# A change to a kernel

A Trainium2 kernel in Tile for eight cores. Each change is traced through the code before it is run; then its result is given, and at the end why.

## The inputs

From the reference program:

~~~python
D_MODEL = 1024
BATCH = 1
SEQ = 1024
DEPTH = 1
D_MIX = D_MODEL
GDN_HEADS = 4
GDN_DK = 128
GDN_DV = 128
MLSTM_HEADS = 4
MLSTM_DK = 128
MLSTM_DV = 128
N_DIR = 2
CONV_K = 5
CHUNK = 64
PEER_HEADS = 8
PEER_NKEYS = 128
PEER_N = PEER_NKEYS * PEER_NKEYS
PEER_DKEY = 256
PEER_TOPK = 16
PEER_BLOCK = 128
EPS = 1e-6
GDN_QK = GDN_HEADS * GDN_DK
GDN_V = GDN_HEADS * GDN_DV
ML_QK = MLSTM_HEADS * MLSTM_DK
ML_V = MLSTM_HEADS * MLSTM_DV
SPLIT_SIZES = (GDN_QK, GDN_QK, GDN_V, GDN_V, N_DIR * GDN_HEADS, N_DIR * GDN_HEADS,
               ML_QK, ML_QK, ML_V, ML_V, N_DIR * MLSTM_HEADS, N_DIR * MLSTM_HEADS)
D_IN = sum(SPLIT_SIZES)
kernel_name = "hybrid_gdn_mlstm_peer_block"
_drawn_inputs = setup_float32
def setup_float32(seed: int = 0) -> dict:
    key = jax.random.key(0)
    ks = jax.random.split(key, 20)
    f32 = jnp.float32
    nrm = lambda k, shp, sc: jax.random.normal(k, shp, f32) * sc
    dt = jnp.exp(jax.random.uniform(ks[5], (DEPTH, N_DIR, GDN_HEADS), f32,
                                    np.log(1e-3).astype(np.float32), np.log(1e-1).astype(np.float32)))
    return {
        "x": nrm(ks[0], (BATCH, SEQ, D_MODEL), 1.0),
        "norm1_g": 1.0 + nrm(ks[1], (DEPTH, D_MODEL), 0.02),
        "w_in": nrm(ks[2], (DEPTH, D_MODEL, D_IN), D_MODEL ** -0.5),
        "conv_w": nrm(ks[3], (DEPTH, 2 * GDN_QK + GDN_V, CONV_K), CONV_K ** -0.5),
        "gdn_a_log": jnp.log(jax.random.uniform(ks[4], (DEPTH, N_DIR, GDN_HEADS), f32, 1.0, 16.0)),
        "gdn_dt_bias": jnp.log(jnp.expm1(dt)),
        "gdn_norm_g": 1.0 + nrm(ks[6], (DEPTH, GDN_DV), 0.02),
        "mlstm_i_bias": nrm(ks[7], (DEPTH, N_DIR, MLSTM_HEADS), 0.1),
        "mlstm_f_bias": jax.random.uniform(ks[8], (DEPTH, N_DIR, MLSTM_HEADS), f32, 3.0, 6.0),
        "mlstm_norm_g": 1.0 + nrm(ks[9], (DEPTH, ML_V), 0.02),
        "w_out": nrm(ks[10], (DEPTH, D_MIX, D_MODEL), D_MIX ** -0.5),
        "norm2_g": 1.0 + nrm(ks[11], (DEPTH, D_MODEL), 0.02),
        "peer_wq": nrm(ks[12], (DEPTH, D_MODEL, PEER_HEADS * PEER_DKEY), D_MODEL ** -0.5),
        "peer_keys": nrm(ks[13], (DEPTH, PEER_HEADS, 2, PEER_NKEYS, PEER_DKEY // 2), (PEER_DKEY // 2) ** -0.5),
        "peer_u": nrm(ks[14], (DEPTH, PEER_N, D_MODEL), D_MODEL ** -0.5),
        "peer_v": nrm(ks[15], (DEPTH, PEER_N, D_MODEL), PEER_HEADS ** -0.5),
        "normf_g": 1.0 + nrm(ks[16], (D_MODEL,), 0.02),
    }
def setup_float32(seed=0):
    import zlib
    import numpy as np
    out = dict(_drawn_inputs(seed))
    spreads = {}
    factors = {'gdn_norm_g': 35.623,
     'mlstm_i_bias': 7.752,
     'mlstm_norm_g': 41.871,
     'normf_g': 23.404,
     'norm2_g': 16.866}
    for name, (base, spread) in spreads.items():
        noise = np.random.default_rng([zlib.crc32(name.encode()), seed]).standard_normal(out[name].shape)
        drawn = base * np.exp(spread * noise) if base else spread * noise
        out[name] = __import__('jax').numpy.asarray(drawn.astype(out[name].dtype))
    for name, factor in factors.items():
        out[name] = (out[name] * factor).astype(out[name].dtype)
    return out
def setup_inputs():
    return {k: jnp.asarray(v).astype(jnp.bfloat16) for k, v in setup_float32(0).items()}
~~~

## The kernel

This version passes the check below. Parts that the changes do not touch are left out, as marked.

~~~python
import numpy as np
import concourse.bass as bass
import concourse.tile as tile
from concourse import mybir
from concourse.kernels.custom_comms.mesh import tile_mesh_allgather_device, tile_mesh_alltoall_device
dt = mybir.dt
F32, F16, BF, I32 = dt.float32, dt.float16, dt.bfloat16, dt.int32
ALU = mybir.AluOpType
ACT = mybir.ActivationFunctionType
AX = mybir.AxisListType
GROUPS = [list(range(8))]
ALL = ("core_a", "core_b", "hbm")
EPS = 1e-6
DBG = None
def input_shard_spec():
    return {"peer_u": (None, ALL, None), "peer_v": (None, ALL, None)}
def _consts():
    i = np.arange(128)
    ident = np.eye(128)
    bd = lambda s: (i[:, None] // s == i[None, :] // s) * 1.0
    c16 = np.concatenate(
        [
# ... lines 23 to 30 left out
            np.tile(i[None, :], (128, 1)),
# ... lines 32 to 48 left out
    ci = np.concatenate([np.tile(i[None, :], (128, 1)), np.tile(np.array(codes)[None, :], (128, 1))], 1).astype(np.int32)
    return c16, c32, perm, core, ci
def kernel(tc, ins, outs):
    nc = tc.nc
    T, V, S, G, Y = nc.tensor, nc.vector, nc.scalar, nc.gpsimd, nc.sync
# ... lines 54 to 61 left out
    dd = pid % 2
    def bc(ap, n):
        return ap.unsqueeze(2).to_broadcast([ap.shape[0], ap.shape[1], n])
    def bcm(ap, n):
        return ap.unsqueeze(1).to_broadcast([ap.shape[0], n, ap.shape[1]])
    v8 = lambda ap: ap.rearrange("p (a b) -> p a b", a=8)
    def dbg(name, ap):
        if DBG is not None:
            DBG(nc, name, ap)
    win = ins["w_in"][0].rearrange("(k p) c -> p k c", p=128)
    x = ins["x"][0]
    cpool = tc.alloc_tile_pool(name="cst", bufs=1)
    c16 = cpool.tile([128, c16n.shape[1]], F16, name="c16")
    c32 = cpool.tile([128, 384], F32, name="c32")
    perm = cpool.tile([128, 128], F16, name="perm")
    core = cpool.tile([128, 16], F32, name="core")
    ci = cpool.tile([128, 178], I32, name="ci")
    id16, J16, m_bd, m_o16, m_o32, m_o64, m_sl, m_iu, iota = (c16[:, 128 * n : 128 * n + 128] for n in range(9))
    id32, tri32, one32 = (c32[:, 128 * n : 128 * n + 128] for n in range(3))
    eps = cpool.tile([128, 1], F32, name="eps")
    V.memset(eps[:], EPS)
    onesb = cpool.tile([128, 128], BF, name="onesb")
    V.memset(onesb[:], 1.0)
    rs16 = cpool.tile([128, 1], F32, name="rs16")
    ln16 = cpool.tile([128, 1], F32, name="ln16")
    V.memset(ln16[:], float(np.log(16.0)))
    lnq = cpool.tile([128, 1], F32, name="lnq")
    V.memset(lnq[:], float(-0.5 * np.log(128.0)))
    big = tc.alloc_tile_pool(name="big", bufs=1)
    UT = big.tile([128, 8, 2048], BF, name="UT")
    keysT = big.tile([128, 16, 128], BF, name="keysT", tag="kt")
    h2T = big.tile([128, 2, 8, 64], F16, name="h2T", tag="h2T")
    S.preload_act_table_set("natural_log_exp_and_others")
    pA = tc.alloc_tile_pool(name="pA", bufs=1)
    pw = tc.alloc_tile_pool(name="pw", bufs=2)
    dpool = tc.alloc_tile_pool(name="dram", bufs=1, space=bass.MemoryType.DRAM)
    ps = tc.alloc_tile_pool(name="ps", bufs=2, space=bass.MemoryType.PSUM)
    def P1():
        return ps.tile([128, 512], F32, tag="b1", name="b1", bufs=5)
    def P16():
        return ps.tile([128, 1024], F16, tag="b1", name="b1h", bufs=5)
    def Q1():
        return ps.tile([128, 512], F32, tag="bg", name="bg", bufs=3)
    def Q16():
        return ps.tile([128, 1024], F16, tag="bg", name="bgh", bufs=3)
    v4 = lambda ap: ap.rearrange("p (a b) -> p a b", a=4)
    HS = [slice(0, 512), slice(512, 1024)]
    Y.dma_start(out=perm[:], in_=permd[bass.ds(dd, 1), :, :].rearrange("a p f -> (a p) f"))
    xs = big.tile([128, 8, 1024], BF, name="xs", tag="hx")
    def ldx(j):
        Y.dma_start(out=xs[:, j, :], in_=x[bass.ds((dd * (7 - 2 * j) + j) * 128, 128), :])
    g1T = cpool.tile([128, 8], BF, name="g1T")
    OFF = [0, 512, 1024, 2064, 2576, 3088]
    Wraw = [pA.tile([128, 8, 128], BF, name=f"W{g}") for g in range(6)]
    Wg = [w[:].bitcast(F16) for w in Wraw]
    Wgt = pA.tile([128, 8, 32], BF, name="Wgt")
    Wvg = pA.tile([128, 8, 160], F16, name="Wvg")
    def ldw(g):
        Y.dma_start(out=Wraw[g][:], in_=win[:, :, bass.ds(hh * 128 + OFF[g], 128)])
    for j in range(4):
        ldx(j)
    S.dma_start(out=g1T[:], in_=ins["norm1_g"][0].rearrange("(k p) -> p k", p=128), allow_slow_non_contiguous=True)
    S.dma_start(out=core[:], in_=cored[bass.ds(pid, 1), :, :].rearrange("a p f -> (a p) f"))
# ... lines 125 to 133 left out
    cw = pA.tile([128, 3, 5], BF, name="cw")
    for g in range(3):
        Y.dma_start(out=cw[:, g, :], in_=ins["conv_w"][0][bass.ds(hh * 128 + 512 * g, 128), :])
    bia = pA.tile([128, 4, 8], BF, name="bia")
# ... lines 138 to 142 left out
    xo = pA.tile([128, 1024], BF, name="xo")
    Y.dma_start(out=xo[:], in_=x[bass.ds(pid * 128, 128), :])
    Wz8 = big.tile([128, 8, 512], BF, name="Wz0", tag="sc")
    Y.dma_start(out=Wz8[:], in_=win[:, :, 1536:2048])
    Wz9 = [pA.tile([128, 4, 512], BF, name=f"Wz1{hf}", tag=f"z{hf}") for hf in range(2)]
    for hf in range(2):
        Y.dma_start(out=Wz9[hf][:], in_=win[:, hf * 4 : hf * 4 + 4, 3600:4112])
    ngb = pA.tile([128, 640], BF, name="ngb")
# ... lines 151 to 156 left out
    ss = pA.tile([128, 9], F32, name="ss")
    rs = pA.tile([128, 9], F32, name="rs")
    def rsqrt(out, in_, scale, tmpname, bias=None):
        t = pw.tile(list(in_.shape), F32, name=tmpname, tag=tmpname)
        S.activation(t[:], in_, ACT.Ln, bias=eps[:], scale=scale)
        if bias is None:
            S.activation(out, t[:], ACT.Exp, scale=-0.5)
        else:
            S.activation(out, t[:], ACT.Exp, scale=-0.5, bias=bias)
    xTa = pA.tile([128, 8, 1024], F16, name="xT", tag="y")
    def xT(k, sl):
        return xTa[:, k, sl]
    G.tensor_tensor(Wvg[:, :, 128:160], Wgt[:], bc(g1T[:], 32), op=ALU.mult)
    G.tensor_tensor(Wvg[:, :, 0:128], Wraw[5][:], bc(g1T[:], 128), op=ALU.mult)
    va = pA.tile([128, 8, 129], F16, name="va")
    V.memset(va[:, :, 128:129], 1.0)
    gsl = pw.tile([128, 32, 8], F32, name="gsl", tag="dmn")
    for g in (1, 0, 2, 3, 4):
        G.tensor_tensor(Wg[g], Wraw[g][:], bc(g1T[:], 128), op=ALU.mult)
    for j in range(8):
        jk = pw.tile([128, 1024], BF, name="jk", tag="dif")
        xn = pw.tile([128, 1024], F16, name="xn", tag="xn")
# ... lines 179 to 184 left out
        pt = P16()
# ... lines 186 to 204 left out
    weff = pA.tile([128, 3, 5], F32, name="weff")
# ... lines 206 to 208 left out
    dg = pA.tile([128, 3, 5, 128], F16, name="dg", tag="dg")
    def taps(g):
        for tp in range(5):
            V.tensor_scalar(dg[:, g, tp, :], id16, weff[:, g, tp : tp + 1], None, op0=ALU.mult)
    def proj(P, g, n):
        p = P()
        for k in range(8):
            T.matmul(p[:], lhsT=Wg[g][:, k, :], rhs=xT(k, HS[n]), start=k == 0, stop=k == 7)
        return p
    pps, cvs = {}, {}
    def projpad(P, g, n):
        if n == 0:
            pps[g] = pA.tile([128, 1028], F16, name=f"pp{g}", tag=f"pp{g % 2}")
            G.memset(pps[g][:, 0:2], 0.0)
            G.memset(pps[g][:, 1026:1028], 0.0)
        p = proj(P, g, n)
        (V.tensor_copy if n and g == 1 else S.copy)(pps[g][:, 2 + n * 512 : 514 + n * 512], p[:])
    def convsilu(P, g, n):
        if n == 0:
            cvs[g] = pA.tile([128, 1024], F16, name=f"cv{g}")
        c, pp = cvs[g], pps[g]
        p = P()
        for tp in range(5):
            T.matmul(p[:], lhsT=dg[:, g, tp, :], rhs=pp[:, tp + n * 512 : tp + n * 512 + 512], start=tp == 0, stop=tp == 4)
        e = pw.tile([128, 512], F32, name="se", tag="se")
        S.activation(e[:], p[:], ACT.Exp, scale=-1.0)
        S.activation(e[:], e[:], ACT.Ln, bias=1.0)
        S.activation(e[:], e[:], ACT.Exp, scale=-1.0)
        V.tensor_tensor(c[:, HS[n]], p[:], e[:], op=ALU.mult)
    def l2n(P, g, n):
        hs, c = HS[n], cvs[g]
        sq = pw.tile([128, 512], BF, name="sq", tag="dif")
        V.tensor_tensor(sq[:], c[:, hs], c[:, hs], op=ALU.mult)
        rn = pw.tile([128, 512], F32, name="rn", tag="dmn")
        pn = P()
        T.matmul(pn[:], lhsT=onesb[:], rhs=sq[:], start=True, stop=True)
        S.activation(rn[:], pn[:], ACT.Ln, bias=eps[:])
        if g:
            S.activation(rn[:], rn[:], ACT.Exp, scale=-0.5)
        else:
            S.activation(rn[:], rn[:], ACT.Exp, scale=-0.5, bias=lnq[:])
        V.tensor_tensor(c[:, hs], c[:, hs], rn[:], op=ALU.mult)
    bsel = pA.tile([128, 4, 8], F32, name="bsel")
    V.tensor_tensor(bsel[:], bia[:], bcm(core[:, 2:10], 4), op=ALU.mult)
    b4 = pA.tile([128, 4], F32, name="b4")
    V.reduce_sum(b4[:], bsel[:], axis=AX.X)
    gx = pA.tile([128, 8, 4], F32, name="gx")
    V.reduce_sum(gx[:].rearrange("p a b -> p (a b)"), gsl[:], axis=AX.X)
    zg = pA.tile([128, 8, 4], F32, name="zg")
    V.tensor_scalar(zg[:, :, 0], gx[:, :, 0], b4[:, 1:2], None, op0=ALU.add)
# ... lines 259 to 261 left out
    sp = pA.tile([128, 8, 4], F32, name="sp")
# ... lines 263 to 266 left out
    ea = pA.tile([128, 1], F32, name="ea")
    S.activation(ea[:], b4[:, 0:1], ACT.Exp)
    gg = pA.tile([128, 8], F32, name="gg")
    V.tensor_scalar(gg[:], sp[:, :, 0], ea[:], -1.0, op0=ALU.mult, op1=ALU.mult)
    beta = pA.tile([128, 8], F32, name="beta")
    S.activation(beta[:], sp[:, :, 1], ACT.Exp, scale=-1.0)
    lf = pA.tile([128, 8], F32, name="lf")
    V.tensor_scalar(lf[:], sp[:, :, 3], -1.0, None, op0=ALU.mult)
    lnb = pA.tile([128, 8], F32, name="lnb")
    V.tensor_scalar(lnb[:], sp[:, :, 1], -1.0, None, op0=ALU.mult)
    nbeta = pA.tile([128, 8], F32, name="nbeta")
    V.tensor_scalar(nbeta[:], beta[:], -1.0, None, op0=ALU.mult)
    cs = pA.tile([128, 32], F32, name="cs")
    gcum, gl = cs[:, 0:8], cs[:, 8:16]
    Ebc = pA.tile([128, 1024], F16, name="Ebc")
    DT = pA.tile([128, 8, 128], F16, name="DT")
    Dm = pA.tile([128, 8, 128], F16, name="Dm")
    eg = pA.tile([128, 8], F32, name="eg")
    gt = pA.tile([128, 8], F32, name="gt")
    egl = pA.tile([128, 8], F32, name="egl")
    nbe = pA.tile([128, 8], F32, name="nbe")
    def cumul():
        pc = P1()
        T.matmul(pc[:, 0:8], lhsT=tri32, rhs=gg[:], start=True, stop=True)
        T.matmul(pc[:, 8:16], lhsT=one32, rhs=gg[:], start=True, stop=True)
        T.matmul(pc[:, 16:24], lhsT=tri32, rhs=lf[:], start=True, stop=True)
        T.matmul(pc[:, 24:32], lhsT=one32, rhs=lf[:], start=True, stop=True)
        V.tensor_copy(cs[:], pc[:, 0:32])
    def decay(n):
        h4 = slice(n * 4, n * 4 + 4)
        pgb = P1()
        for b in range(4):
            T.matmul(pgb[:, b * 128 : b * 128 + 128], lhsT=gg[:, n * 4 + b : n * 4 + b + 1].to_broadcast([128, 128]), rhs=tri32, start=True, stop=True)
        dif = pw.tile([128, 4, 128], F32, name="dif", tag="dif")
        V.tensor_tensor(dif[:], v4(pgb[:]), bc(gcum[:, h4], 128), op=ALU.subtract)
        dmn = pw.tile([128, 4, 128], F32, name="dmn", tag="dmn")
        V.tensor_scalar(dmn[:], dif[:], 0.0, None, op0=ALU.min)
        V.tensor_scalar(dif[:], dif[:], 0.0, None, op0=ALU.max)
        for b in range(4):
            S.activation(Dm[:, n * 4 + b, :], dif[:, b, :], ACT.Exp, scale=-1.0, bias=lnb[:, n * 4 + b : n * 4 + b + 1])
        V.tensor_tensor(Dm[:, h4, :], Dm[:, h4, :], bcm(m_sl, 4), op=ALU.mult)
        S.activation(Ebc[:, HS[n]], pgb[:], ACT.Exp)
        S.activation(DT[:, h4, :], dmn[:], ACT.Exp)
        G.tensor_tensor(DT[:, h4, :], DT[:, h4, :], bcm(m_iu, 4), op=ALU.mult)
    def colexp():
        S.activation(eg[:], gcum, ACT.Exp)
        S.activation(gt[:], gl, ACT.Exp)
        V.tensor_tensor(egl[:], gl, gcum, op=ALU.subtract)
        S.activation(egl[:], egl[:], ACT.Exp)
        V.tensor_tensor(nbe[:], nbeta[:], eg[:], op=ALU.mult)
    N = Dm
    QK = DT
    vb = pA.tile([128, 8, 128], F16, name="vb")
    kbe = pA.tile([128, 8, 128], F16, name="kbe")
    kd = pA.tile([128, 8, 128], F16, name="kd")
    ktv = pA.tile([128, 8, 128], F16, name="ktv")
    mq = pA.tile([128, 1024], F16, name="mq")
    mk = pA.tile([128, 1024], F16, name="mk")
    gz = pA.tile([128, 2, 4, 128], F16, name="gz")
    Y1 = pA.tile([128, 8, 256], F16, name="Y1")
    pre = pA.tile([128, 9], F32, name="pre")
    Fc = pA.tile([128, 8], F32, name="Fc")
    av = pA.tile([128, 8], F32, name="av")
    avr = pA.tile([8, 128], F32, name="avr")
    Mc = pA.tile([128, 8], F32, name="Mc")
    Mb = big.tile([128, 1024], F32, name="Mb", tag="x2")
    enm = pA.tile([128, 8], F32, name="enm")
    avd = dpool.tile([8, 128], F32, name="avd")
    Md = dpool.tile([8, 128], F32, name="Md")
    def runmax():
        V.memset(pre[:], 0.0)
        V.tensor_tensor_scan(pre[:, 1:9], cs[:, 24:32], cs[:, 24:32], 0.0, op0=ALU.add, op1=ALU.bypass)
        V.tensor_tensor(Fc[:], cs[:, 16:24], pre[:, 0:8], op=ALU.add)
        V.tensor_tensor(av[:], zg[:, :, 2], Fc[:], op=ALU.subtract)
        pa = P1()
        T.transpose(pa[0:8, 0:128], av[:], id32)
        V.tensor_copy(avr[:], pa[0:8, 0:128])
        S.dma_start(out=avd[:], in_=avr[:])
        S.dma_start(out=Mb[:], in_=avd[:].rearrange("a b -> (a b)").partition_broadcast(128))
    def runmax2():
        V.tensor_tensor_scan(Mb[:], Mb[:], Mb[:], 0.0, op0=ALU.max, op1=ALU.max)
        S.dma_start(out=Md[:].rearrange("a b -> (a b)").unsqueeze(0), in_=Mb[0:1, :])
        S.dma_start(out=Mc[:], in_=Md[:].rearrange("a b -> b a"), allow_slow_non_contiguous=True)
        V.tensor_tensor(enm[:], Fc[:], Mc[:], op=ALU.add)
        S.activation(enm[:], enm[:], ACT.Exp, scale=-1.0)
    Pm = [pA.tile([128, (8 - j) * 128], F16, name=f"Pm{j}") for j in range(8)]
    def decays(j0, n):
        for j in range(j0, j0 + n):
            w = (8 - j) * 128
            S.activation(Pm[j][:, 0:w], Mb[:, j * 128 :], ACT.Exp, scale=-1.0, bias=av[:, j : j + 1])
            G.affine_select(Pm[j][:, 0:128], Pm[j][:, 0:128], pattern=[[1, 128]], compare_op=ALU.is_ge, fill=0.0, base=0, channel_multiplier=-1)
    def qk(hf):
        kT, qT = cvs[1], cvs[0]
        pq = Q1()
        for b in range(4):
            sl = slice((hf * 4 + b) * 128, (hf * 4 + b) * 128 + 128)
            T.matmul(pq[:, b * 128 : b * 128 + 128], lhsT=kT[:, sl], rhs=qT[:, sl], start=True, stop=True)
        h4 = slice(hf * 4, hf * 4 + 4)
        V.tensor_tensor(QK[:, h4, :], v4(pq[:]), DT[:, h4, :], op=ALU.mult)
        G.tensor_tensor(qT[:, HS[hf]], qT[:, HS[hf]], Ebc[:, HS[hf]], op=ALU.mult)
    def ktok():
        ptk = Q16()
        for b in range(8):
            T.transpose(ptk[:, b * 128 : b * 128 + 128], cvs[1][:, b * 128 : b * 128 + 128], id16)
        S.copy(ktv[:], v8(ptk[:]))
        G.tensor_tensor(kbe[:], ktv[:], bc(nbe[:], 128), op=ALU.mult)
        G.tensor_tensor(kd[:], ktv[:], bc(egl[:], 128), op=ALU.mult)
    def vtok():
        ptv = Q16()
        for b in range(8):
            T.transpose(ptv[:, b * 128 : b * 128 + 128], cvs[2][:, b * 128 : b * 128 + 128], id16)
        S.copy(vb[:], v8(ptv[:]))
        G.tensor_tensor(vb[:], vb[:], bc(beta[:], 128), op=ALU.mult)
    def mproj(g, n):
        p = proj(Q1, g, n)
        if g == 3:
            S.copy(mq[:, HS[n]], p[:])
        else:
            S.mul(mk[:, HS[n]], p[:], 128.0**-0.5)
    hos = {}
    def own_h():
        jk = pw.tile([128, 1024], BF, name="jk", tag="dif")
        xon = pw.tile([128, 1024], F16, name="xn", tag="xn")
        S.activation(jk[:], xo[:], ACT.Square, accum_out=ss[:, 8:9])
        rsqrt(rs[:, 8:9], ss[:, 8:9], 1.0 / 1024, "rt1")
        V.tensor_scalar(xon[:], xo[:], rs[:, 8:9], None, op0=ALU.mult)
        hos["n"] = xon
    def own_t():
        xon = hos["n"]
        pt = Q16()
        for k in range(8):
            T.transpose(pt[:, k * 128 : k * 128 + 128], xon[:, k * 128 : k * 128 + 128], id16)
        hoT = pw.tile([128, 8, 128], F16, name="hoT", tag="xn")
        V.tensor_tensor(hoT[:], v8(pt[:]), bc(g1T[:], 128), op=ALU.mult)
        hos["t"] = hoT
    def bg_qv():
        taps(0)
        projpad(Q1, 0, 0)
        yield
        projpad(Q1, 0, 1)
        taps(2)
        yield
        convsilu(Q1, 0, 0)
        yield
        convsilu(Q1, 0, 1)
        yield
        projpad(Q1, 2, 0)
        yield
        projpad(Q1, 2, 1)
        yield
        l2n(Q1, 0, 0)
        yield
        l2n(Q1, 0, 1)
        yield
        ktok()
        yield
        convsilu(Q1, 2, 0)
        yield
        convsilu(Q1, 2, 1)
        yield
        qk(0)
# ... lines 428 to 446 left out
    def bg_ml():
# ... lines 448 to 452 left out
        def gzmm(n):
            p = Q1()
            for k in range(8):
                T.matmul(p[:], lhsT=hoT[:, k, :], rhs=Wz8[:, k, :] if n == 0 else Wz9[k // 4][:, k % 4, :], start=k == 0, stop=k == 7)
            t = pw.tile([128, 512], F32, name="gzt", tag="se")
            S.activation(t[:], p[:], ACT.Exp, scale=-1.0)
            S.activation(t[:], t[:], ACT.Ln, bias=1.0)
            S.activation(t[:], t[:], ACT.Exp, scale=-1.0)
            return p, t
        def gzev(n, p, t):
            gv = gz[:, n, :, :]
            if n == 0:
                V.tensor_tensor(t[:], p[:], t[:], op=ALU.mult)
                V.tensor_tensor(gv, v4(t[:]), bcm(ngb[:, 0:128], 4), op=ALU.mult)
            else:
                V.tensor_tensor(gv, v4(t[:]), v4(ngb[:, 128:640]), op=ALU.mult)
        def pmm(j):
            w = (8 - j) * 128
            r = []
            for c0 in range(0, w, 512):
                cw_ = min(512, w - c0)
                pq = Q1()
                T.matmul(pq[:, 0:cw_], lhsT=mk[:, j * 128 : j * 128 + 128], rhs=mq[:, j * 128 + c0 : j * 128 + c0 + cw_], start=True, stop=True)
                V.tensor_tensor(Pm[j][:, c0 : c0 + cw_], pq[:, 0:cw_], Pm[j][:, c0 : c0 + cw_], op=ALU.mult)
        def pvo(b):
            po = Q1()
            for j in range(b + 1):
                T.matmul(po[:, 0:129], lhsT=Pm[j][:, (b - j) * 128 : (b - j) * 128 + 128], rhs=va[:, j, :], start=j == 0, stop=j == b)
            dn = pw.tile([128, 1], F32, name="dn", tag="dn")
            V.tensor_scalar(dn[:], po[:, 128:129], -1.0, enm[:, b : b + 1], op0=ALU.mult, op1=ALU.max)
            V.tensor_tensor(dn[:], po[:, 128:129], dn[:], op=ALU.max)
            V.reciprocal(dn[:], dn[:])
            S.activation(Y1[:, bass.ds(dd * (7 - 2 * b) + b, 1), 128:256], po[:, 0:128].unsqueeze(1), ACT.Copy, scale=dn[:])
        pmm(0)
        yield
# ... lines 488 to 512 left out
        def __init__(self, *gens):
            self.q = [g() for g in gens]
        def fill(self, n=1):
            while n and self.q:
                try:
                    next(self.q[0])
                    n -= 1
                except StopIteration:
                    self.q.pop(0)
        def until(self, left):
            while len(self.q) > left:
                self.fill()
    bg = Bg(bg_qv, bg_ml)
    fill = bg.fill
    taps(1)
    projpad(P1, 1, 0)
    projpad(P1, 1, 1)
    fill()
    convsilu(P1, 1, 0)
    cumul()
    fill()
    convsilu(P1, 1, 1)
    l2n(P1, 1, 0)
    decay(0)
    fill()
    l2n(P1, 1, 1)
    decay(1)
    runmax()
    colexp()
    kT = cvs[1]
    NT = pA.tile([128, 8, 128], F16, name="NT")
    Tm, TT, Pa, PaT, Z = (pA.tile([128, 8, 128], F16, name=n) for n in ("Tm", "TT", "Pa", "PaT", "Z"))
    No = [pA.tile([128, 8, 128], F16, name=f"No{i}") for i in range(3)]
    for hf in range(2):
        h4 = slice(hf * 4, hf * 4 + 4)
        pk = P1()
        for b in range(4):
            sl = slice((hf * 4 + b) * 128, (hf * 4 + b) * 128 + 128)
            T.matmul(pk[:, b * 128 : b * 128 + 128], lhsT=kT[:, sl], rhs=kT[:, sl], start=True, stop=True)
        V.tensor_tensor(N[:, h4, :], v4(pk[:]), Dm[:, h4, :], op=ALU.mult)
        fill()
        ptn = P16()
        for b in range(4):
            T.transpose(ptn[:, b * 128 : b * 128 + 128], N[:, hf * 4 + b, :], id16)
        S.copy(NT[:, h4, :], v4(ptn[:, 0:512]))
        V.tensor_tensor(Pa[:, h4, :], N[:, h4, :], bcm(m_bd, 4), op=ALU.mult)
        V.tensor_tensor(PaT[:, h4, :], NT[:, h4, :], bcm(m_bd, 4), op=ALU.mult)
        V.tensor_tensor(Tm[:, h4, :], Pa[:, h4, :], bcm(id16, 4), op=ALU.add)
        V.tensor_tensor(TT[:, h4, :], PaT[:, h4, :], bcm(id16, 4), op=ALU.add)
        for i, m in enumerate([m_o16, m_o32, m_o64]):
            G.tensor_tensor(No[i][:, h4, :], NT[:, h4, :], bcm(m, 4), op=ALU.mult)
    def mm4(hf, lhs, rhs):
        p = P1()
        for b in range(4):
            T.matmul(p[:, b * 128 : b * 128 + 128], lhsT=lhs[:, hf * 4 + b, :], rhs=rhs[:, hf * 4 + b, :], start=True, stop=True)
        return v4(p[:])
    for lv in range(3):
        for hf in range(2):
            h4 = slice(hf * 4, hf * 4 + 4)
            a = mm4(hf, PaT, Pa)
            b_ = mm4(hf, Pa, PaT)
            S.copy(Pa[:, h4, :], a)
            S.copy(PaT[:, h4, :], b_)
            fill()
        for hf in range(2):
# ... lines 578 to 584 left out
    for lv in range(3):
        for hf in range(2):
            h4 = slice(hf * 4, hf * 4 + 4)
            a = mm4(hf, No[lv], Tm)
            (S.copy if hf else V.tensor_copy)(Z[:, h4, :], a)
        fill()
        for hf in range(2):
# ... lines 592 to 602 left out
    nwT = pA.tile([128, 8, 128], F16, name="nwT", tag="NT")
    for hf in range(2):
        a = mm4(hf, kbe, TT)
        S.copy(nwT[:, hf * 4 : hf * 4 + 4, :], a)
    St = pA.tile([128, 128], F16, name="St")
    V.memset(St[:], 0.0)
    for b in range(8):
        pv = P1()
        T.matmul(pv[:, 0:128], lhsT=TT[:, b, :], rhs=vb[:, b, :], start=True, stop=False)
        T.matmul(pv[:, 0:128], lhsT=nwT[:, b, :], rhs=St[:], start=False, stop=True)
        vn = pw.tile([128, 128], F16, name="vn", tag="vn")
        V.tensor_copy(vn[:], pv[:, 0:128])
        if b < 7:
            pS = P1()
            T.matmul(pS[:, 0:128], lhsT=kd[:, b, :], rhs=vn[:], start=True, stop=True)
        po = P1()
        T.matmul(po[:, 0:128], lhsT=qd[:, b * 128 : b * 128 + 128], rhs=St[:], start=True, stop=False)
        T.matmul(po[:, 0:128], lhsT=QK[:, b, :], rhs=vn[:], start=False, stop=True)
        if b < 7:
            V.scalar_tensor_tensor(St[:], St[:], gt[:, b : b + 1], pS[:, 0:128], op0=ALU.mult, op1=ALU.add)
        S.copy(Y1[:, bass.ds(dd * (7 - 2 * b) + b, 1), 0:128], po[:, 0:128].unsqueeze(1))
        fill(2)
    bg.until(0)
    dbg("Y1", Y1[:])
    g2b = pA.tile([128, 1024], BF, name="g2b", tag="dg")
    Y.dma_start(out=g2b[:], in_=ins["norm2_g"][0].partition_broadcast(128))
    wo = []
    for m in range(8):
        wo.append(pA.tile([128, 1024], BF, name=f"wo{m}", tag=f"W{m}" if m < 6 else f"pp{m - 6}"))
        Y.dma_start(out=wo[m][:], in_=ins["w_out"][0][m * 128 : m * 128 + 128, :])
    wqA = pA.tile([128, 4, 2048], BF, name="wqA", tag="y")
# ... lines 634 to 636 left out
    for k in range(4, 8):
        w = pA.tile([128, 2048], BF, name=f"wq{k}", tag=f"z{k - 4}" if k < 6 else f"f{k}")
        wqs.append(w[:])
        Y.dma_start(out=w[:], in_=ins["peer_wq"][0][k * 128 : k * 128 + 128, :])
    R1 = big.tile([128, 8, 256], F16, name="R1", tag="x2")
    tile_mesh_alltoall_device(tc, R1[:], Y1[:], replica_groups=GROUPS)
    R1v = R1[:].rearrange("p (h d) f -> p h d f", d=2)
    yss = pA.tile([128, 8], F32, name="yss")
    yr = pA.tile([128, 8], F32, name="yr")
    y16 = pA.tile([128, 8, 128], F16, name="y16", tag="No0")
    yT = pA.tile([128, 8, 128], F16, name="yT", tag="No1")
    warm = Q1()
    def keep(n, dep):
        for _ in range(n):
            T.matmul(warm[:], lhsT=id16, rhs=dep, start=True, stop=True)
    keep(10, Y1[:, 2:4, :])
    pys = []
    for n in range(2):
        py = P1()
        T.matmul(py[:], lhsT=id16, rhs=R1v[:, 2 * n : 2 * n + 2, 0, :], start=True, stop=False)
        T.matmul(py[:], lhsT=J16, rhs=R1v[:, 2 * n : 2 * n + 2, 1, :], start=False, stop=True)
        pys.append(py)
    keep(8, R1[:, 0:2, :])
    yz = pw.tile([128, 2, 4, 128], F16, name="yz", tag="dmn")
    for n in range(2):
        ysq = pw.tile([128, 512], F32, name="ysq", tag="dif")
        S.activation(ysq[:], pys[n][:], ACT.Square)
        V.tensor_tensor(yz[:, n], pys[n][:].rearrange("p (h x d) -> p h x d", h=2, x=2), gz[:, :, 2 * n : 2 * n + 2, :].rearrange("p x h d -> p h x d"), op=ALU.mult)
        V.reduce_sum(yss[:, n * 4 : n * 4 + 4], v4(ysq[:]), axis=AX.X)
    rsqrt(yr[:], yss[:], 1.0 / 128, "rt3")
    for n in range(2):
        pt = P16()
        m4 = slice(n * 4, n * 4 + 4)
        V.tensor_tensor(y16[:, m4, :], yz[:, n], bc(yr[:, m4], 128), op=ALU.mult)
        for a in range(4):
            T.transpose(pt[:, a * 128 : a * 128 + 128], y16[:, n * 4 + a, :], id16)
        (S.copy if n else V.tensor_copy)(yT[:, m4, :], v4(pt[:, 0:512]))
    keep(4, yz[:, 0])
    x2 = big.tile([128, 1024], F32, name="x2", tag="x2")
    s2 = pA.tile([128, 4], F32, name="s2")
    jk2 = pA.tile([128, 1024], BF, name="jk2", tag="No2")
    pxs = [P1(), P1()]
    for m in range(4):
        for n in range(2):
            T.matmul(pxs[n][:], lhsT=yT[:, m, :], rhs=wo[(m % 2) * 4 + m // 2][:, HS[n]], start=m == 0, stop=False)
    for n in range(2):
        for m in range(4, 8):
            T.matmul(pxs[n][:], lhsT=yT[:, m, :], rhs=wo[(m % 2) * 4 + m // 2][:, HS[n]], start=False, stop=m == 7)
    hq = pA.tile([128, 1024], F16, name="hq", tag="Z")
    hqT = pA.tile([128, 8, 128], F16, name="hqT", tag="Pa")
    for n in range(2):
        ns = HS[n]
        V.tensor_tensor(x2[:, ns], pxs[n][:], xo[:, ns], op=ALU.add)
        S.activation(jk2[:, ns], x2[:, ns], ACT.Square, accum_out=s2[:, n : n + 1])
        V.scalar_tensor_tensor(hq[:, ns], x2[:, ns], 1.0 / 16, g2b[:, ns], op0=ALU.mult, op1=ALU.mult)
        pt = P16()
        for k in range(4):
            T.transpose(pt[:, k * 128 : k * 128 + 128], hq[:, (n * 4 + k) * 128 : (n * 4 + k) * 128 + 128], id16)
        S.copy(hqT[:, n * 4 : n * 4 + 4, :], v4(pt[:, 0:512]))
        keep(4, hq[:, ns])
    dbg("x2", x2[:])
    V.tensor_tensor(s2[:, 2:3], s2[:, 0:1], s2[:, 1:2], op=ALU.add)
    rsqrt(rs16[:], s2[:, 2:3], 1.0 / 1024, "rt4", bias=ln16[:])
    dgr = pA.tile([128, 128], F16, name="dgr")
    V.tensor_scalar(dgr[:], id16, rs16[:], None, op0=ALU.mult)
    ph = [P1(), P1()]
    for n in range(2):
        for k in range(4):
            T.matmul(ph[n][:, k * 128 : k * 128 + 128], lhsT=hq[:, (n * 4 + k) * 128 : (n * 4 + k) * 128 + 128], rhs=dgr[:], start=True, stop=True)
    h2all = big.tile([128, 2, 8, 512], F16, name="h2all", tag="hx")
    for a in range(2):
        for n in range(2):
            (S.copy if n else V.tensor_copy)(h2T[:, a, n * 4 : n * 4 + 4, :], v4(ph[n][:])[:, :, a * 64 : a * 64 + 64])
    with tc.collective(replica_groups=GROUPS, shared_outs=[h2all[:, 0], h2all[:, 1]], sems=2) as cc:
        for a in range(2):
            cc.remote_dma_broadcast_einops(h2all[:, a], h2T[:, a].rearrange("p k t -> p (k t)"), remote_sem=cc.sems[a], repeat="R p f -> S p R f")
        for a in range(2):
            cc.wait_inc(cc.sems[a], 16, acquire=[h2all[:, a]])
    qy = [pA.tile([128, 4, 128], F16, name=f"qy{q}", tag=f"Pm{q}") for q in range(4)]
    for q in range(4):
        p = P1()
        for n in range(4):
            for k in range(8):
                T.matmul(p[:, n * 128 : n * 128 + 128], lhsT=wqs[k][:, (q * 4 + n) * 128 : (q * 4 + n) * 128 + 128], rhs=hqT[:, k, :], start=k == 0, stop=k == 7)
        S.copy(qy[q][:], p[:].rearrange("p (a b) -> p a b", a=4))
    sc = big.tile([128, 2048], F32, name="sc", tag="sc")
    for q in range(4):
        p = P1()
        for n in range(4):
            T.matmul(p[:, n * 128 : n * 128 + 128], lhsT=qy[q][:, n, :], rhs=keysT[:, q * 4 + n, :], start=True, stop=True)
        V.scalar_tensor_tensor(
            sc[:, q * 512 : q * 512 + 512].bitcast(I32).rearrange("p (a b) -> p a b", a=4), p[:].bitcast(I32).rearrange("p (a b) -> p a b", a=4), -128, bcm(ci[:, 0:128], 4), op0=ALU.bitwise_and, op1=ALU.bitwise_or
        )
    dbg("sc", sc[:])
    ps.release()
    dpool.release()
    pw.release()
    pA.release()
    pB = tc.alloc_tile_pool(name="pB", bufs=1)
    pv_ = tc.alloc_tile_pool(name="pv", bufs=3)
    ps = tc.alloc_tile_pool(name="ps2", bufs=2, space=bass.MemoryType.PSUM)
    act = pB.tile([128, 4, 8, 16, 32], F16, name="act")
    Vs = pB.tile([128, 16, 1024], BF, name="Vs")
    Y.dma_start(out=Vs[:], in_=ins["peer_v"][0].rearrange("(j p) d -> p j d", p=128))
    gfb = pB.tile([128, 1024], BF, name="gfb")
    S.dma_start(out=gfb[:], in_=ins["normf_g"][:].partition_broadcast(128))
    imat = big.tile([128, 128, 16], F16, name="imat", tag="kt")
    G.tensor_copy(imat[:], bc(iota, 16))
    St3 = big.tile([128, 8, 128], F16, name="St3", tag="h2T")
    G.memset(St3[:], 0.0)
    def uphase(j, n):
        p = ps.tile([128, 512], F32, tag="u", name="pu", bufs=4)
        for k in range(8):
            T.matmul(p[:].rearrange("p (r t) -> p r t", r=8), lhsT=UT[:, k, j * 128 : j * 128 + 128], rhs=h2all[:, n, :, k * 64 : k * 64 + 64], start=k == 0, stop=k == 7)
        return S.activation(act[:, 2 * n : 2 * n + 2, :, j, :].rearrange("p q r t -> p r q t"), p[:].rearrange("p (r q t) -> p r q t", r=8, q=2), ACT.Gelu)
    s16 = pB.tile([128, 16, 16], F32, name="s16")
    for g in range(16):
        src = sc[:, g * 128 : g * 128 + 128]
        V.max(out=s16[:, g, 0:8], in_=src)
        sc2 = pv_.tile([128, 128], F32, name="sc2", tag="sc2", bufs=2)
        V.match_replace(out=sc2[:], in_to_replace=s16[:, g, 0:8], in_values=src, imm_value=-3.0e38)
        V.max(out=s16[:, g, 8:16], in_=sc2[:])
    ii = pB.tile([128, 256], I32, name="ii")
    V.tensor_scalar(ii[:], s16[:].rearrange("p a b -> p (a b)").bitcast(I32), 127, None, op0=ALU.bitwise_and)
    idf = pB.tile([128, 8, 2, 16], F16, name="idf")
    V.tensor_copy(idf[:].rearrange("p a b c -> p (a b c)"), ii[:])
    CB = pB.tile([128, 8, 50], F32, name="CB")
# ... lines 764 to 769 left out
    V.tensor_tensor(CB[:, :, 42:50], sv[:, :, 0, 8:16], sv[:, :, 1, 0:1].to_broadcast([128, 8, 8]), op=ALU.add)
    CBi = CB[:].bitcast(I32)
    V.scalar_tensor_tensor(CBi, CBi, -256, bcm(ci[:, 128:178], 8), op0=ALU.bitwise_and, op1=ALU.bitwise_or)
    best = pB.tile([128, 8, 16], F32, name="best")
    for h in range(8):
        V.max(out=best[:, h, 0:8], in_=CB[:, h, :])
        cb2 = pv_.tile([128, 50], F32, name="cb2", tag="cb2")
        V.match_replace(out=cb2[:], in_to_replace=best[:, h, 0:8], in_values=CB[:, h, :], imm_value=-3.0e38)
        V.max(out=best[:, h, 8:16], in_=cb2[:])
    bi = best[:].rearrange("p a b -> p (a b)").bitcast(I32)
    IJ = pB.tile([128, 3, 128], F32, name="IJ")
    gate = IJ[:, 2, :].rearrange("p (a b) -> p a b", a=8)
    V.tensor_tensor(gate, best[:], best[:, :, 0:1].to_broadcast([128, 8, 16]), op=ALU.subtract)
    S.activation(gate, gate, ACT.Exp, scale=rs16[:])
    zs = pB.tile([128, 8], F32, name="zs")
    V.reduce_sum(zs[:], gate, axis=AX.X)
    V.reciprocal(zs[:], zs[:])
    V.tensor_tensor(gate, gate, bc(zs[:], 16), op=ALU.mult)
    cI = pB.tile([128, 2, 128], I32, name="cI")
    V.tensor_scalar(cI[:, 0, :], bi, 4, 15, op0=ALU.logical_shift_right, op1=ALU.bitwise_and)
    V.tensor_scalar(cI[:, 1, :], bi, 15, None, op0=ALU.bitwise_and)
    cF = pB.tile([128, 2, 128], F16, name="cF")
    V.tensor_copy(cF[:], cI[:])
    for q in range(2):
        for hf in range(2):
            E = V if q == 0 else G
            eq = pB.tile([128, 64, 16], F16, name=f"eq{q}", tag="eq")
            V.tensor_tensor(eq[:], bc(cF[:, q, hf * 64 : hf * 64 + 64], 16), bcm(iota[:, 0:16], 64), op=ALU.is_equal)
            e4 = eq[:].rearrange("p (h k) i -> p h k i", h=4)
            E.tensor_tensor(e4, e4, idf[:, hf * 4 : hf * 4 + 4, q, :].unsqueeze(2).to_broadcast([128, 4, 16, 16]), op=ALU.mult)
            V.reduce_sum(IJ[:, q, hf * 64 : hf * 64 + 64], eq[:], axis=AX.X)
    dbg("IJ", IJ[:])
    IJT = pB.tile([128, 3, 128], F16, name="IJT")
    Gs, Gr = {}, {}
    def ijt():
        ptj = ps.tile([128, 512], F32, tag="g", name="pg", bufs=4)
        for q in range(3):
            T.transpose(ptj[:, q * 128 : q * 128 + 128], IJ[:, q, :], id32)
        V.tensor_copy(IJT[:].rearrange("p a b -> p (a b)"), ptj[:, 0:384])
    def gbatch(m):
        q, hf = m // 2, m % 2
        tsl = slice(m * 16, m * 16 + 16)
        if hf == 0:
            Gs[q] = pv_.tile([128, 128, 32], F16, name="Gs", tag="Gs", bufs=2)
        A = pv_.tile([128, 128, 16], F16, name="A", tag="A", bufs=2)
        B = pv_.tile([128, 128, 16], F16, name="B", tag="B", bufs=2)
        V.tensor_tensor(A[:], imat[:], bcm(IJT[:, 0, tsl], 128), op=ALU.is_equal)
        V.tensor_tensor(A[:], A[:], bcm(IJT[:, 2, tsl], 128), op=ALU.mult)
        V.tensor_tensor(B[:], imat[:], bcm(IJT[:, 1, tsl], 128), op=ALU.is_equal)
        for t4 in range(4):
            pgt = ps.tile([128, 512], F32, tag="g", name="pg", bufs=4)
            for tt in range(4):
                T.matmul(pgt[:, tt * 128 : tt * 128 + 128], lhsT=B[:, :, t4 * 4 + tt], rhs=A[:, :, t4 * 4 + tt], start=True, stop=True)
            o = hf * 16 + t4 * 4
            (V.tensor_copy if t4 == 3 and m < 5 else S.copy)(Gs[q][:, :, o : o + 4].rearrange("p i t -> p t i"), pgt[:].rearrange("p (t i) -> p t i", t=4))
        if hf == 1:
            Gr[q] = pB.tile([128, 8, 512], F16, name="Gr", tag="gr", bufs=3)
            tile_mesh_alltoall_device(tc, Gr[q][:], Gs[q][:].rearrange("p (s i) t -> p s (i t)", s=8), replica_groups=GROUPS)
    def gmul(q, lo, hi):
        a = act[:, q, :, lo:hi, :].rearrange("p r i t -> p r (i t)")
        V.tensor_tensor(a, a, Gr[q][:, :, lo * 32 : hi * 32], op=ALU.mult)
    Pr = {}
    def vphase(q, fill):
        Pp = pv_.tile([128, 8, 8, 32], F16, name="Pp", tag="Gs", bufs=2)
        for c in range(8):
            p = ps.tile([128, 512], F32, tag="g", name="pvv", bufs=4)
            for i in range(16):
                T.matmul(p[:, 0:256].rearrange("p (r t) -> p r t", r=8), lhsT=Vs[:, i, c * 128 : c * 128 + 128], rhs=act[:, q, :, i, :], start=i == 0, stop=i == 15)
            (S.copy if c % 2 or q < 2 else V.tensor_copy)(Pp[:, :, c, :], p[:, 0:256].rearrange("p (r t) -> p r t", r=8))
            fill(c)
        Pr[q] = pB.tile([128, 8, 256], F16, name="Pr", tag="gr", bufs=3)
        tile_mesh_alltoall_device(tc, Pr[q][:], Pp[:].rearrange("p s c t -> p s (c t)"), replica_groups=GROUPS)
    s3 = pB.tile([128, 4], F32, name="s3")
    of = pB.tile([128, 1024], BF, name="of")
    oall = big.tile([128, 8, 1024], BF, name="oall", tag="hx")
    outv = outs[0][0].rearrange("(r p) f -> p r f", p=128)
    def tsum(q):
        sl = slice(q * 32, q * 32 + 32)
        if q == 3:
            p = ps.tile([128, 512], F32, tag="g", name="psm", bufs=4)
            for r in range(8):
                T.matmul(p[:, 0:256], lhsT=id16, rhs=Pr[q][:, r, :], start=r == 0, stop=r == 7)
            V.tensor_copy(St3[:, :, sl], p[:, 0:256].rearrange("p (c t) -> p c t", c=8))
        else:
            sm = pv_.tile([128, 4, 256], F32, name="sm", tag="A", bufs=2)
            V.tensor_tensor(sm[:], Pr[q][:, 0:4, :], Pr[q][:, 4:8, :], op=ALU.add)
            V.tensor_tensor(sm[:, 0:2, :], sm[:, 0:2, :], sm[:, 2:4, :], op=ALU.add)
            V.tensor_tensor(St3[:, :, sl], sm[:, 0, :].rearrange("p (c t) -> p c t", c=8), sm[:, 1, :].rearrange("p (c t) -> p c t", c=8), op=ALU.add)
    def tail(q):
        sl = slice(q * 32, q * 32 + 32)
        for n in range(2):
            po = ps.tile([128, 512], F32, tag="u", name="pfin", bufs=4)
            for c in range(4):
                T.matmul(po[:, c * 128 : c * 128 + 128], lhsT=St3[:, n * 4 + c, :], rhs=id16, start=True, stop=True)
            V.tensor_tensor(x2[sl, HS[n]], x2[sl, HS[n]], po[sl, :], op=ALU.add)
            S.activation(of[sl, HS[n]], x2[sl, HS[n]], ACT.Square, accum_out=s3[sl, n : n + 1])
        V.tensor_tensor(s3[sl, 2:3], s3[sl, 0:1], s3[sl, 1:2], op=ALU.add)
        S.activation(s3[sl, 3:4], s3[sl, 2:3], ACT.Ln, scale=1.0 / 1024, bias=eps[sl, :])
        for n in range(2):
            V.tensor_tensor(x2[sl, HS[n]], x2[sl, HS[n]], gfb[sl, HS[n]], op=ALU.mult)
        S.activation(s3[sl, 2:3], s3[sl, 3:4], ACT.Exp, scale=-0.5)
        V.tensor_scalar(of[sl, HS[0]], x2[sl, HS[0]], s3[sl, 2:3], None, op0=ALU.mult)
        S.mul(of[sl, HS[1]], x2[sl, HS[1]], s3[sl, 2:3])
        tile_mesh_allgather_device(tc, oall[sl, :, :], of[sl, :], "R P F -> S P R F", replica_groups=GROUPS)
        Y.dma_start(out=outv[sl, :, :], in_=oall[sl, :, :])
    for j in range(4):
        uphase(j, 0)
    for j in range(16):
        lastg = uphase(j, 1)
        if 4 <= j + 4 < 16:
            uphase(j + 4, 0)
        if j == 9:
            ijt()
        if j == 15:
            gmul(0, 0, 13)
        if j >= 11:
            gbatch(j - 11)
    with tc.issue_after(lastg.ins):
        S.preload_act_table_set("natural_log_exp_and_others")
    def at(**kw):
        return lambda c: kw[f"c{c}"]() if f"c{c}" in kw else None
    with tc.manual_schedule(engines={mybir.EngineType.PE, mybir.EngineType.Activation, mybir.EngineType.DVE, mybir.EngineType.Pool}):
        gmul(0, 13, 16)
        vphase(0, at(c1=lambda: gbatch(5), c3=lambda: gbatch(6), c5=lambda: gbatch(7), c7=lambda: gmul(1, 0, 16)))
        vphase(1, at(c4=lambda: tsum(0), c6=lambda: (gmul(2, 0, 16), tail(0))))
        vphase(2, at(c1=lambda: gmul(3, 0, 16), c2=lambda: tsum(1), c4=lambda: tail(1)))
        vphase(3, at(c2=lambda: tsum(2), c4=lambda: tail(2)))
        tsum(3)
        tail(3)
    ps.release()
    pv_.release()
    pB.release()
    big.release()
    cpool.release()
~~~

## The check

Each version is built for the chip and then run in the instruction-level simulator with its race detector on. The run must end, and the outputs must be finite and agree with the reference within bounds. A version can fail by a data race, a semaphore race, a deadlock, NaN or inf, wrong values, a read of memory that it has not written, or a refusal by the build. The simulator fills memory that was never written with NaN and refuses most reads of bytes that still belong to an earlier tile. Tile gives a tile its slot at its first write; tiles of one tag take their slots in the order in which the code first writes them, while other ready work may be reordered; a deadlock over slots is found when the kernel is built. The race detector takes semaphore waits and drains, with what follows from them, as order. Queue order serves between TensorE's matmuls and transposes, except in the row-tile case below; on another engine it does not order a compute instruction's write after an earlier compute instruction's read, whatever the distance. It also counts as data races, when nothing orders them, two engines on one PSUM bank and 32-partition quadrant, reads included; two matmuls from different row tiles of one tiling mode into one bank and quadrant; and two Pool instructions in which different Q7 cores both read or both write the same 16 partitions, the cores being counted from each operand's start partition. A wait on an engine's compute instruction covers its earlier compute instructions. Most reads of SBUF or PSUM bytes last written under another tensor's name are refused, padding included.

## Change 1, to the kernel above

~~~diff
--- before.py
+++ after.py
@@ -648,30 +648,39 @@
     warm = Q1()
     def keep(n, dep):
         for _ in range(n):
-            T.matmul(warm[:], lhsT=id16, rhs=dep, start=True, stop=True)
-    keep(10, Y1[:, 2:4, :])
+            T.matmul(warm[0 : dep.shape[1], :], lhsT=dep, rhs=c16[:, 0:512], start=True, stop=True)
+    keep(6, Y1[:, 3, 0:128])
     pys = []
     for n in range(2):
         py = P1()
         T.matmul(py[:], lhsT=id16, rhs=R1v[:, 2 * n : 2 * n + 2, 0, :], start=True, stop=False)
         T.matmul(py[:], lhsT=J16, rhs=R1v[:, 2 * n : 2 * n + 2, 1, :], start=False, stop=True)
         pys.append(py)
-    keep(8, R1[:, 0:2, :])
+    keep(5, R1[:, 0, 0:128])
     yz = pw.tile([128, 2, 4, 128], F16, name="yz", tag="dmn")
-    for n in range(2):
-        ysq = pw.tile([128, 512], F32, name="ysq", tag="dif")
-        S.activation(ysq[:], pys[n][:], ACT.Square)
+    ysq = pw.tile([128, 512], F32, name="ysq", tag="dif")
+    ysj = pw.tile([128, 128], F32, name="ysj", tag="dif")
+    def yzmul(n):
         V.tensor_tensor(yz[:, n], pys[n][:].rearrange("p (h x d) -> p h x d", h=2, x=2), gz[:, :, 2 * n : 2 * n + 2, :].rearrange("p x h d -> p h x d"), op=ALU.mult)
-        V.reduce_sum(yss[:, n * 4 : n * 4 + 4], v4(ysq[:]), axis=AX.X)
+    S.activation(ysq[:], pys[0][:], ACT.Square)
+    yzmul(1)
+    yzmul(0)
+    V.reduce_sum(yss[:, 0:4], v4(ysq[:]), axis=AX.X)
+    for a in range(4):
+        S.activation(ysj[:], pys[1][:, a * 128 : a * 128 + 128], ACT.Square, accum_out=yss[:, 4 + a : 5 + a])
+    keep(3, yz[:, 0, 0, :])
     rsqrt(yr[:], yss[:], 1.0 / 128, "rt3")
+    keep(4, yr[:].bitcast(F16))
     for n in range(2):
         pt = P16()
         m4 = slice(n * 4, n * 4 + 4)
-        V.tensor_tensor(y16[:, m4, :], yz[:, n], bc(yr[:, m4], 128), op=ALU.mult)
+        if n == 0:
+            V.tensor_tensor(y16[:, m4, :], yz[:, n], bc(yr[:, m4], 128), op=ALU.mult)
         for a in range(4):
+            if n:
+                S.mul(y16[:, 4 + a, :], yz[:, 1, a, :], yr[:, 4 + a : 5 + a])
             T.transpose(pt[:, a * 128 : a * 128 + 128], y16[:, n * 4 + a, :], id16)
-        (S.copy if n else V.tensor_copy)(yT[:, m4, :], v4(pt[:, 0:512]))
-    keep(4, yz[:, 0])
+        V.tensor_copy(yT[:, m4, :], v4(pt[:, 0:512]))
     x2 = big.tile([128, 1024], F32, name="x2", tag="x2")
     s2 = pA.tile([128, 4], F32, name="s2")
     jk2 = pA.tile([128, 1024], BF, name="jk2", tag="No2")
@@ -689,11 +698,7 @@
         V.tensor_tensor(x2[:, ns], pxs[n][:], xo[:, ns], op=ALU.add)
         S.activation(jk2[:, ns], x2[:, ns], ACT.Square, accum_out=s2[:, n : n + 1])
         V.scalar_tensor_tensor(hq[:, ns], x2[:, ns], 1.0 / 16, g2b[:, ns], op0=ALU.mult, op1=ALU.mult)
-        pt = P16()
-        for k in range(4):
-            T.transpose(pt[:, k * 128 : k * 128 + 128], hq[:, (n * 4 + k) * 128 : (n * 4 + k) * 128 + 128], id16)
-        S.copy(hqT[:, n * 4 : n * 4 + 4, :], v4(pt[:, 0:512]))
-        keep(4, hq[:, ns])
+        keep(4, hq[:, n * 512 : n * 512 + 128])
     dbg("x2", x2[:])
     V.tensor_tensor(s2[:, 2:3], s2[:, 0:1], s2[:, 1:2], op=ALU.add)
     rsqrt(rs16[:], s2[:, 2:3], 1.0 / 1024, "rt4", bias=ln16[:])
@@ -712,21 +717,31 @@
             cc.remote_dma_broadcast_einops(h2all[:, a], h2T[:, a].rearrange("p k t -> p (k t)"), remote_sem=cc.sems[a], repeat="R p f -> S p R f")
         for a in range(2):
             cc.wait_inc(cc.sems[a], 16, acquire=[h2all[:, a]])
-    qy = [pA.tile([128, 4, 128], F16, name=f"qy{q}", tag=f"Pm{q}") for q in range(4)]
-    for q in range(4):
+    for n in range(2):
+        pt = P16()
+        for k in range(4):
+            T.transpose(pt[:, k * 128 : k * 128 + 128], hq[:, (n * 4 + k) * 128 : (n * 4 + k) * 128 + 128], id16)
+        (S.copy if n else V.tensor_copy)(hqT[:, n * 4 : n * 4 + 4, :], v4(pt[:, 0:512]))
+    sc = big.tile([128, 2048], F32, name="sc", tag="sc")
+    def query(q):
+        qy = pA.tile([128, 4, 128], F16, name=f"qy{q}", tag=f"Pm{q}")
         p = P1()
         for n in range(4):
             for k in range(8):
                 T.matmul(p[:, n * 128 : n * 128 + 128], lhsT=wqs[k][:, (q * 4 + n) * 128 : (q * 4 + n) * 128 + 128], rhs=hqT[:, k, :], start=k == 0, stop=k == 7)
-        S.copy(qy[q][:], p[:].rearrange("p (a b) -> p a b", a=4))
-    sc = big.tile([128, 2048], F32, name="sc", tag="sc")
-    for q in range(4):
-        p = P1()
+        S.copy(qy[:], v4(p[:]))
+        return qy
+    def score(q, qy):
+        p = Q1()
         for n in range(4):
-            T.matmul(p[:, n * 128 : n * 128 + 128], lhsT=qy[q][:, n, :], rhs=keysT[:, q * 4 + n, :], start=True, stop=True)
-        V.scalar_tensor_tensor(
-            sc[:, q * 512 : q * 512 + 512].bitcast(I32).rearrange("p (a b) -> p a b", a=4), p[:].bitcast(I32).rearrange("p (a b) -> p a b", a=4), -128, bcm(ci[:, 0:128], 4), op0=ALU.bitwise_and, op1=ALU.bitwise_or
-        )
+            T.matmul(p[:, n * 128 : n * 128 + 128], lhsT=qy[:, n, :], rhs=keysT[:, q * 4 + n, :], start=True, stop=True)
+        V.scalar_tensor_tensor(v4(sc[:, q * 512 : q * 512 + 512].bitcast(I32)), v4(p[:].bitcast(I32)), -128, bcm(ci[:, 0:128], 4), op0=ALU.bitwise_and, op1=ALU.bitwise_or)
+    last = query(0)
+    for q in range(1, 4):
+        nxt = query(q)
+        score(q - 1, last)
+        last = nxt
+    score(3, last)
     dbg("sc", sc[:])
     ps.release()
     dpool.release()
@@ -878,21 +893,21 @@
         lastg = uphase(j, 1)
         if 4 <= j + 4 < 16:
             uphase(j + 4, 0)
-        if j == 9:
+        if j == 6:
             ijt()
         if j == 15:
             gmul(0, 0, 13)
-        if j >= 11:
-            gbatch(j - 11)
+        if j >= 8:
+            gbatch(j - 8)
     with tc.issue_after(lastg.ins):
         S.preload_act_table_set("natural_log_exp_and_others")
     def at(**kw):
         return lambda c: kw[f"c{c}"]() if f"c{c}" in kw else None
     with tc.manual_schedule(engines={mybir.EngineType.PE, mybir.EngineType.Activation, mybir.EngineType.DVE, mybir.EngineType.Pool}):
         gmul(0, 13, 16)
-        vphase(0, at(c1=lambda: gbatch(5), c3=lambda: gbatch(6), c5=lambda: gbatch(7), c7=lambda: gmul(1, 0, 16)))
-        vphase(1, at(c4=lambda: tsum(0), c6=lambda: (gmul(2, 0, 16), tail(0))))
-        vphase(2, at(c1=lambda: gmul(3, 0, 16), c2=lambda: tsum(1), c4=lambda: tail(1)))
+        vphase(0, at(c2=lambda: gmul(1, 0, 16), c6=lambda: gmul(2, 0, 16)))
+        vphase(1, at(c1=lambda: gmul(3, 0, 16), c4=lambda: tsum(0), c6=lambda: tail(0)))
+        vphase(2, at(c2=lambda: tsum(1), c4=lambda: tail(1)))
         vphase(3, at(c2=lambda: tsum(2), c4=lambda: tail(2)))
         tsum(3)
         tail(3)
~~~

### Trace

**Step 1. The hunks in order.**
- `keep`: data is now stationary, `c16[:, 0:512]` is moving, and the output is `warm[0 : dep.shape[1], :]`, in one tag `bg` bank.
- yz block: `ysq` and the new `ysj` use tag `dif`. `yss[:, 4:8]` now comes from ScalarE accumulator outputs. There is a new `keep(4, yr[:].bitcast(F16))`, and half of `y16` moves to ScalarE.
- hq block: the transposes move below the broadcast, leaving a `keep` on 128 columns.
- `query`/`score`: interleaved, with scores now in tag `bg` banks and `sc` requested earlier.
- Loop: `ijt` at j=6 and `gbatch(0..7)` at j=8..15. The later `gmul` calls move within the `vphase` callbacks.

**Step 2. Shapes in `keep`.** `Y1[:, 3, 0:128]`, `R1[:, 0, 0:128]`, `yz[:, 0, 0, :]` and `hq[:, n*512 : n*512+128]` are all [128,128] F16, so M=128 and N=512. `yr` is [128,8] F32, which casts to [128,16] F16 and gives `warm[0:16, :]`. The moving operand is the first four constant blocks, all F16. The output is 2048 bytes, one bank. K is 128 everywhere, so there is one row tile. Every use has `start=True`, and nothing reads `warm`. The shapes are legal.

**Step 3. Who wrote the operands?** `Y1` is filled before `bg.until(0)`, `R1` by the all-to-all, `yz[:, 0]` by `yzmul(0)` just above, `yr` by `rsqrt`, and `hq` by the preceding VectorE line. No unwritten bytes are read.

**Step 4. What values does the cast `yr` hold?** `yr` is the fp32 result of an Exp, roughly `(mean square)^-0.5`. Each word splits into two halves.
- The high half has the fp16 exponent field full only for fp32 magnitudes near 2^121, so it is finite.
- The low half is sixteen low mantissa bits. Its fp16 exponent field is fp32 mantissa bits 10 to 14. If these bits are spread, all five are ones in about one word of 32.

There are 128 × 8 = 1024 words, so about 32 low halves decode as fp16 NaN or inf. The chance of none is near (31/32)^1024, about 1e-14.

The matmul forms `sum_k dep[k, m] * c16[k, n]`. The first constant block is `id16`, mostly zeros. NaN × 0 is NaN, and inf × 0 is NaN as well. An odd column m with one bad partition therefore makes its row of `warm` NaN. With 8 such columns of 128 words, nearly every odd row becomes NaN.

Does this reach an output? `warm` is only written, and the next `keep` overwrites rows 0 to 127 with `start=True`. No output carries it. The NaN does appear in a PE operand and in PSUM on the way. The check's wording lists NaN or inf as a failure, while its output condition speaks of outputs. The Trainium skill does not say how the simulator treats a discarded NaN, so this stays open as the chief suspicion.

**Step 5. yz block.** `dif` has two slots sized by a [128,1024] BF tile, 2048 bytes. `ysq` takes 2048 and `ysj` 512, first written in that order. ScalarE reads `pys[0]` while VectorE reads `pys[1]`, which are separate banks. `yzmul(0)` then shares `pys[0]` with the ScalarE read, and the four Squares share `pys[1]` with `yzmul(1)`. Two readers on one bank would be an error by the Trainium skill's PSUM page, but the framework serializes same-bank accesses of two engines within a tensor. This closes.

`yss` columns: for n=1, `v4` gave index 4+a over columns a·128..a·128+127, and the new slices are the same. `y16[:, 4 + a, :]` is scaled by `yr[:, 4+a : 5+a]`, the former broadcast value. The [P,1] fp32 scale is legal on ScalarE. Values hold.

**Step 6. Tag `b1`, five banks.** The order is py0, py1, pt0, pt1, px0, then px1 in py0's place, ph0, ph1, two `pt`, four `query` banks. px1 waits for py0's readers, Square and `yzmul(0)`, both earlier. ph0 waits for py1's, likewise earlier. ph1 takes pt0's bank, whose copy to `yT` precedes. No cycle.

Tag `bg`, three banks: `warm` holds one until its last `keep`, before the first `score`. `score(0)`, `score(1)` and `score(2)` can take banks and are evacuated in turn. `score(q-1)` follows `query(q)`, so `last` is the right tile: q=1 scores 0, q=3 scores 2, and the final call scores 3. Each `qy` has its own tag `Pm{q}`.

**Step 7. hq and sc.** `hqT` (tag `Pa`) is written from `hq` before `query(0)` reads it, and nothing takes `hq`'s tag between. `h2T` still comes from `ph`, formed before the broadcast. `sc` has tag `sc`, whose earlier tile `Wz8` is last read in `gzmm`. Good.

**Step 8. Tag `gr`, three slots, in first-write order.** Gr0 (j=9), Gr1 (j=11), Gr2 (j=13), Gr3 (j=15), Pr0, Pr1, Pr2, Pr3.
- Gr3 needs Gr0's slot. Gr0's readers are `gmul(0, 0, 13)`, before `gbatch(7)`, and `gmul(0, 13, 16)`, which stands after it in the code.

Is that a cycle? `gmul(0, 13, 16)` reads `act` and Gr0, both independent of Gr3. On VectorE it follows the A/B builds of `gbatch(7)`, which need no Gr3. It may be scheduled while the all-to-all of Gr3 waits. A cycle would require `manual_schedule` to hold its first instruction behind everything before it. No printed line shows that, so some risk remains.
- Pr0 needs Gr1, released at c2 of `vphase(0)`. Pr1 needs Gr2 (c6). Pr2 needs Gr3 (c1 of `vphase(1)`). Pr3 needs Pr0 (`tsum(0)`). All are earlier.

**Step 9. Tags `Gs` and `g`.** Gs2 waits for the send of Gs0 and Gs3 for Gs1. Pp0 waits for Gs2 and Pp1 for Gs3, whose send needs only step 8's release. Banks of `g` are all evacuated at once.

**Step 10. Data for the new places.** `ijt` at j=6 reads `IJ`, already traced. `gbatch(0)` at j=8 follows it. `gmul(q)` for q=1 precedes `vphase(1)`, q=2 precedes `vphase(2)` and q=3 precedes `vphase(3)`. `tsum(0)` comes after Pr0. Values are right.

**Step 11. Weighing.** Shapes, banks, order and arithmetic hold. Two doubts stand. The Gr3 order can be resolved by reordering ready VectorE work. The fp32 bits read as fp16 produce NaN practically on every run, in a PE product that nobody reads. If NaN is judged on the way, the run should stop at `keep(4, yr[:].bitcast(F16))`, ahead of anything in the loop. A pass remains quite possible if only consumed values matter. The forecast leans to the NaN.

Verdict before the run: it produces NaN or inf (chance of passing: 46 in 100).

### Result

The version produced NaN or inf.

~~~text
concourse.bass_interp.WorkerFailure: Worker process crashed during simulation: 1 (exit code 1), 2 (exit code 1), 3 (exit code 1), 4 (exit code 1), 5 (exit code 1), 6 (exit code 1), 7 (exit code 1), 8 (exit code 1)
Worker 1 raised bass_rust.NonfiniteError: the PE array's copy of I-1463's weights has 32 nan elements, 1.5625%
(The other workers' errors are in this exception's `raised`, and on stderr.)
~~~

## Trying a fix

Step 4 found this fault. `yr[:].bitcast(F16)` gives 128 × 16 = 2048 weights, and the message's 32 nan elements are 1.5625% of them. A repair can supply a finite F16 operand that still depends on `yr`; a value conversion does, since EPS bounds `yr` near 1000.

~~~diff
--- before.py
+++ after.py
@@ -671,5 +671,7 @@
     keep(3, yz[:, 0, 0, :])
     rsqrt(yr[:], yss[:], 1.0 / 128, "rt3")
-    keep(4, yr[:].bitcast(F16))
+    yrh = pw.tile([128, 8], F16, name="yrh", tag="vn")
+    V.tensor_copy(yrh[:], yr[:])
+    keep(4, yrh[:])
     for n in range(2):
         pt = P16()
~~~

The copy converts each value, so the PE weights are finite. The other `keep` operands are true F16 values. Tag `vn` has slots of 128 F16 columns and its last reader is in the loop over `b`, so space and slots hold. `warm[0:8, :]` stays in one bank. The main remaining risk is hidden behind the old stop: Gr3 needs the slot that `gmul(0, 13, 16)` releases, and that call now stands later, inside `manual_schedule`. Chance of passing: 71 in 100.

The patched version passed the check.

The run confirms that the converted operand ends the refusal and that the rest of change 1 passes; the patched version was not run on a chip. The patch cures the fault: the operand holds real F16 values and still follows `yr`. It gives up little: the calls load 8 columns in place of 16 and wait for one more VectorE copy. No other printed `keep` call takes a bitcast.

## Why change 1 failed

The rule that decides the case comes from the message: the simulator refuses a plain matmul's non-finite weights even when the product is unused. Before the change no `keep` read `yr`, and each one took F16 data in its own dtype, `Y1`, `R1`, `yz` or `hq`, as the moving operand beside `id16`.

On a chip only the checker objects: `warm` is never read, every `keep` has `start=True`, and the first matmul of a later user of that bank, `score`, also has `start=True`, which by the PSUM page overwrites old data.

The trace in hindsight. The forecast before change 1 was right. Step 4 decided it, with its count of non-finite low halves.

Step 4 is false in "An odd column m" and "nearly every odd row". By the VectorE page the low 16 bits of a word are the first of two packed elements, so the low halves are the even columns 0, 2, ..., 14; the count is unchanged. Its NaN rows in `warm` were not run, since the message stops at the weights.

The result settles step 4's open question: a discarded NaN is refused at the weight copy. The deadlock doubt of step 8 about Gr3 was settled by the same run: a deadlock over slots is found when the kernel is built, and the message comes from the simulation, so the build had already accepted that order. The section on the fix was therefore wrong to call this a risk hidden behind the old stop.

To carry over. When a dummy matmul takes a bitcast of live data as its operand, work out what the reinterpreted bits can be; where the low mantissa bits are spread, the low half of an fp32 word read as fp16 is NaN or inf in about 1 word of 32, and the simulator checks the weights even if nobody reads the product.
